# A change to a kernel

A Trainium2 kernel in raw Bass. Each change is traced through the code before it is run; then its result is given, and at the end why.

## The inputs

From the reference program:

~~~python
D_MODEL = 1024
BATCH = 1
SEQ = 256
DEPTH = 1
MIX_WIDTH = D_MODEL
HYENA_WIDTH = MIX_WIDTH // 2
HYENA_ORDER = 2
HYENA_GROUPS = 8
SHORT_CONV_WIDTH = 3
FILTER_EMB_DIM = 33
FILTER_BANDS = (FILTER_EMB_DIM - 1) // 2
FILTER_HIDDEN = 64
DECAY_TARGET = 1e-2
FAST_DECAY_PCT = 0.3
SLOW_DECAY_PCT = 1.5
ATTN_WIDTH = MIX_WIDTH - HYENA_WIDTH
ATTN_HEADS = 4
ATTN_HEAD_DIM = ATTN_WIDTH // (2 * ATTN_HEADS)
Q_BLOCK = 128
HYENA_COLS = (HYENA_ORDER + 1) * HYENA_WIDTH
IN_COLS = HYENA_COLS + 3 * ATTN_WIDTH
N_EXPERTS = 16
EC_CAPACITY_FACTOR = 2
EXPERT_FF = 2816
NORM_EPS = 1e-6
DEPTH_2 = 2
D_FF = 2816
PLE_DIM = 256
CONV_WIDTH = 3
CONV_CH = 512
S5_CH = 512
S5_GROUP = 16
S5_GROUPS = S5_CH // S5_GROUP
S5_STATE = 64
AB_IN = 3 * CONV_CH + S5_CH
N_HEADS = 8
HEAD_DIM = 128
N_KV_HEADS = 2
IDX_HEADS = 8
IDX_DIM = 64
TOPK_MAX = 256
C_SIZES = (N_HEADS * HEAD_DIM, N_KV_HEADS * HEAD_DIM, N_KV_HEADS * HEAD_DIM,
           IDX_HEADS * IDX_DIM, IDX_DIM, IDX_HEADS)
def setup_inputs(seed=0):
    out = dict(first_inputs(seed))
    for name, value in second_inputs(seed + 1).items():
        if name != "x":
            out[name + "_2"] = value
    return out
def setup_inputs(seed=0):
    import zlib
    import numpy as np
    out = dict(_drawn_inputs(seed))
    spreads = {}
    factors = {'filt_freq': 2.883,
     'hyena_norm_g': 3.883,
     'lambda_k1': 3.225,
     'lambda_k2': 2.883,
     'subln_g': 4.519,
     'ffn_norm_g': 4.702,
     'final_norm_g': 8.278,
     's5_lam_re_2': 64.0,
     's5_lam_im_2': 64.0,
     's5_log_dt_2': 64.0,
     's5_b_re_2': 64.0,
     's5_b_im_2': 64.0,
     's5_c_re_2': 64.0,
     's5_c_im_2': 64.0,
     's5_b_glu_2': 64.0,
     's5_w_glu_2': 2.764}
    for name, (base, spread) in spreads.items():
        noise = np.random.default_rng([zlib.crc32(name.encode()), seed]).standard_normal(out[name].shape)
        drawn = base * np.exp(spread * noise) if base else spread * noise
        out[name] = jnp.asarray(drawn.astype(out[name].dtype))
    for name, factor in factors.items():
        out[name] = (out[name] * factor).astype(out[name].dtype)
    return out
~~~

## The kernel

This version passes the check below. Parts that the changes do not touch are left out, as marked.

~~~python
import math
from contextlib import ExitStack
import numpy as np
import concourse.bass as bass
from concourse import mybir
F32 = mybir.dt.float32
F32R = mybir.dt.float32r
I32 = mybir.dt.int32
ALU = mybir.AluOpType
ACT = mybir.ActivationFunctionType
AX = mybir.AxisListType.X
P = 128
S = 256
ST = S // P
D = 1024
DK = D // P
# ... lines 17 to 27 left out
FG = FF // NG
# ... lines 29 to 44 left out
SLOTS = 8
# ... lines 46 to 72 left out
        self.engine = engine
# ... lines 74 to 78 left out
class Ring:
    def __init__(self):
        self.marks = [0] * WIDE
        self.last = [-1] * WIDE
# ... lines 83 to 85 left out
    def slot_of(n):
        if FIRST_WIDE <= n < FIRST_WIDE + WIDE_USES:
            return (n - FIRST_WIDE + FIRST_WIDE % SLOTS) % WIDE
        return n % SLOTS
# ... lines 90 to 94 left out
        self.last[s] = n
# ... lines 96 to 108 left out
def setup(nc, stack):
# ... lines 110 to 113 left out
    at_arena, at_work = SLOTS * SLOT, SLOTS * SLOT + ARENA
    k.ring = place("ring", 0, [P, SLOTS * SLOT], F32)
    k.arena = place("arena", at_arena, [P, ARENA], F32)
    k.work = place("work", at_work, [P, WORK], F32)
    k.w13 = place("w13", at_work, [P, 2, 2, 2, DK, P], F32R)
    k.w2 = place("w2", at_work + 8192, [P, 2, 2, D], F32R)
    k.hsplit = place("hsplit", at_work - PARTS, [P, 2, DK, S], F32R)
    k.hidsplit = place("hidsplit", at_work - PARTS + 4096, [P, 2, 2, S], F32R)
    k.w_low = place("w_low", 0, [P, SLOTS * SLOT // D, DK, P], F32R)
# ... lines 123 to 129 left out
    k.ps = stack.enter_context(nc.psum_tensor("ps", [P, 8, 512], F32))
    k.norms = 0
    k.h_splits = k.w_splits = 0
    made = {}
    def sem(name):
        if name not in made:
            made[name] = stack.enter_context(nc.semaphore(name))
        return made[name]
    k.sem = sem
    k.vector_order, k.pool_order = InOrder(sem("vector_order")), InOrder(sem("pool_order"))
    k.slot_ready = [k.sem(f"slot_ready{i}") for i in range(WIDE)]
    k.ready = lambda n: k.slot_ready[Ring.slot_of(n)]
    k.slot_freed = k.sem("slot_freed")
    k.use = Ring()
    k.passed = {name: k.sem(f"{name}_passed") for name in ENGINES}
    k.x = k.arena[:, X0:X0 + ST * D].rearrange("p (t d) -> p t d", t=ST)
    k.hT = k.arena[:, HT0:HT0 + DK * S].rearrange("p (k s) -> p k s", k=DK)
    k.ident = fix(k, "ident")
    return k
def fix(k, name):
    a, w = FIX[name]
    return k.arena[:, a:a + w]
def slot(k, n, width=SLOT):
    s = Ring.slot_of(n)
    if s >= SLOTS:
        return k.work[:, (s - SLOTS) * SLOT:(s - SLOTS) * SLOT + width]
    return k.ring[:, s * SLOT:s * SLOT + width]
def area(core, at, width, /, **shape):
    return view(core.arena[:, R0 + at:R0 + at + width], **shape)
def work(core, at, width, /, **shape):
    return view(core.work[:, at:at + width], **shape)
def view(v, /, **shape):
    if not shape:
        return v
    names = list(shape)
    return v.rearrange(f"p ({' '.join(names)} z) -> p {' '.join(names)} z", **shape)
def load_slots(k, sync, weights):
    for n, pairs in weights:
        if k.use.freed[n]:
            sync.wait_ge(k.slot_freed, k.use.freed[n])
        for dst, src in pairs:
            sync.dma_start(dst, src).then_inc(k.ready(n), 16)
def range_reduce(step, vector, out, angle, n):
    magic = 12582912.0
    c1 = 6.28125
    c2 = float(np.float32(np.round((2 * math.pi - c1) * 2 ** 21) / 2 ** 21))
    c3 = float(np.float32(2 * math.pi - c1 - c2))
    step(vector.tensor_scalar(n, angle, 1.0 / (2 * math.pi), magic, ALU.mult, ALU.add))
    step(vector.tensor_scalar(n, n, magic, None, ALU.subtract))
    step(vector.scalar_tensor_tensor(out=out, in0=n, scalar=-c1, in1=angle, op0=ALU.mult, op1=ALU.add))
    step(vector.scalar_tensor_tensor(out=out, in0=n, scalar=-c2, in1=out, op0=ALU.mult, op1=ALU.add))
    step(vector.scalar_tensor_tensor(out=out, in0=n, scalar=-c3, in1=out, op0=ALU.mult, op1=ALU.add))
    return vector.tensor_scalar(out, out, 3.1415925, -3.1415925, ALU.min, ALU.max)
def misc(k, a, w):
    b = FIX["misc"][0]
    return k.arena[:, b + a:b + a + w]
# ... lines 186 to 195 stand in the diff
    k.K, k.Kn = K, Kn
    dft_sb = area(k, 5120, 2048)
    k.Fwd = view(dft_sb[:, 0:1024], t=ST)
    k.Inv = view(dft_sb[:, 1024:2048], m=FM)
    tab = work(k, 1024, 1024)
    decay = view(tab, t=ST)
    w3 = work(k, 2048, 2048)
    taps = work(k, 4096, 4096, t=ST, n=4)
    z_sb = work(k, 8192, 256)
    w1, w2 = work(k, 8448, 64), work(k, 8512, 64)
    arg, hid, nrev = work(k, 8576, 256), work(k, 8832, 256), work(k, 9088, 256)
    mag = work(k, 9344, 1024, b=2)
    inv = work(k, 10368, 1024, o=2)
    xn = area(k, 7168, 2048, t=ST)
    plus = [area(k, 7168 + 1024 * o, 1024, t=ST) for o in range(NORD)]
    minus = [work(k, 0, 1024, t=ST), area(k, 9216, 1024, t=ST)]
    pairs_put = sem("pairs_put")
    ones, ones0 = fix(k, "ones"), fix(k, "ones0")
    stat = misc(k, 0, 8)
    filt = fix(k, "filt")
    def load(sync):
        sync.dma_start(k.x, x.rearrange("b (t p) d -> p (b t) d", p=P)).then_inc(x_loaded, 16)
        sync.dma_start(k.arena[:, 0:LOADED], fixed).then_inc(fixed_loaded, 16)
    def scalar(act):
        for dst, src in ((z_sb[0:EMB, :], zT), (w1[0:EMB, :], filt_w1[0]), (w2[0:HID, :], filt_w2[0]),
                         (w3[0:HID, :], filt_w3[0]), (tab, filt_tables), (dft_sb, dft)):
            act.dma_start(dst, src).then_inc(tables_loaded, 16)
        act.wait_ge(square_sum, 1)
        act.activation(stat[:, 2:4], stat[:, 2:4], ACT.Sqrt).then_inc(root, 1)
        for layer in range(2):
            act.wait_ge(sin_arg, layer + 1)
            act.activation(hid[0:HID, :], arg[0:HID, :], ACT.Sin).then_inc(sin_done, 1)
        for i in range(ST * 4):
            act.wait_ge(taps_put, i + 1)
            if i >= 2:
                act.wait_ge(l1_done, i - 1)
            act.activation(mag[:, i % 2, :], taps[:, i // 4, i % 4, :], ACT.Abs).then_inc(abs_done, 1)
    def tensor(pe):
        pe.wait_ge(fixed_loaded, 16)
        pe.wait_ge(normed, 2)
        for b in range(4):
            for j in range(4):
                kk, t = 2 * b + j // 2, j % 2
                last = pe.transpose(k.ps[:, b, j * P:(j + 1) * P], xn[:, t, kk * P:(kk + 1) * P], k.ident)
            last.then_inc(hT_bank, 1)
        pe.wait_ge(tables_loaded, 16 * 6)
        pe.matmul(k.ps[0:HID, 4, 0:S], w1[0:EMB, :], z_sb[0:EMB, :], start=True, stop=True).then_inc(layer_done, 1)
        pe.wait_ge(sin_done, 1)
        pe.matmul(k.ps[0:HID, 5, 0:S], w2[0:HID, :], hid[0:HID, :], start=True, stop=True).then_inc(layer_done, 1)
        pe.wait_ge(sin_done, 2)
        pe.wait_ge(hT_put, DK)
        for i in range(ST * 4):
            t, n = i // 4, i % 4
            if i >= 4:
                pe.wait_ge(taps_put, i - 3)
            pe.matmul(k.ps[:, i % 4, :], hid[0:HID, t * P:(t + 1) * P], w3[0:HID, n * HY:(n + 1) * HY],
                      start=True, stop=True).then_inc(taps_ready, 1)
        for i in range(ST * 4):
            t, n = i // 4, i % 4
            direction, order = n // 2, n % 2
            pe.wait_ge(abs_done, i + 1)
            pe.matmul(k.ps[:, 6 + order, :], ones0 if direction and t == 0 else ones, mag[:, i % 2, :],
                      start=(t == 0 and direction == 0), stop=(t == ST - 1 and direction == 1)).then_inc(l1_done, 1)
# ... lines 259 to 268 left out
    def vector(dve):
# ... lines 270 to 274 left out
        dve.tensor_scalar(stat[:, 2:4], stat[:, 0:2], 1.0 / D, EPS, ALU.mult, ALU.add).then_inc(square_sum, 1)
        dve.wait_ge(root, 1)
        step(dve.reciprocal(stat[:, 4:6], stat[:, 2:4]))
        for t in range(ST):
            dve.tensor_scalar(xn[:, t, :], k.x[:, t, :], stat[:, 4 + t:5 + t], None, ALU.mult).then_inc(normed, 1)
        dve.wait_ge(fixed_loaded, 16)
        for kk in range(DK):
# ... lines 282 to 284 left out
        for layer in range(2):
# ... lines 286 to 288 left out
            range_reduce(step, dve, arg[0:HID, :], arg[0:HID, :], nrev[0:HID, :]).then_inc(sin_arg, 1)
# ... lines 290 to 304 left out
        dve.wait_ge(l1_done, ST * 4)
# ... lines 306 to 318 left out
def projections(k):
    sem = k.sem
# ... lines 321 to 334 left out
    def tensor(pe):
        for c in range(20):
# ... lines 337 to 341 left out
            for kk in range(DK):
                if c == 0:
                    pe.wait_ge(hT_split, kk + 1)
                for n, (i, j) in enumerate(PASSES):
# ... lines 346 to 349 left out
        for t in range(ST):
            for kk in range(DK):
                for n, (i, j) in enumerate(PASSES):
# ... lines 353 to 358 left out
    def scalar(act):
        def high(c):
            if c % 3 == 0:
                act.wait_ge(k.ready(c // 3), 16)
            act.activation(k.w_high[:, c % HIGHS], raw(c), ACT.Copy).then_inc(win_high, 1)
        for kk in range(DK):
            act.activation(k.hT_high[:, kk, :], k.hT[:, kk, :], ACT.Copy).then_inc(hT_high, 1)
# ... lines 366 to 369 left out
        for c in range(20):
# ... lines 371 to 374 left out
            else:
                act.activation(qk[:, c - 12, :], k.ps[:, c % 6, 0:S], ACT.Copy).then_inc(copied, 1)
            high(c + AHEAD)
        for t in range(ST):
            act.wait_ge(column_done, 21 + t)
            act.activation(v[:, t, :], k.ps[:, 6 + t, :], ACT.Copy)
# ... lines 381 to 385 left out
        for kk in range(DK):
# ... lines 387 to 403 left out
def hyena(k):
    sem = k.sem
# ... lines 406 to 465 left out
    def scalar(act):
        for o in range(NORD):
            act.wait_ge(z_turned, o + 1)
            for t in range(ST):
                act.activation(zs[:, t, :], k.ps[:, t, :], ACT.Copy).then_inc(z_put, 1)
# ... lines 471 to 475 left out
    def vector(dve):
        step = k.vector_order.on(dve)
        step(dve.memset(misc(k, 8, 1), EPS))
        for o in range(NORD):
            for h in range(2):
# ... lines 481 to 485 left out
                for i, (a, b) in enumerate(((re, K[:, o, h, :]), (im, K[:, o, 2 + h, :]),
# ... lines 487 to 515 left out
def attention(k, dist, lam_rows):
    sem = k.sem
    dist_loaded, score_done = sem("dist_loaded"), sem("score_done")
# ... lines 519 to 532 left out
    root = m[:, 8:16]
# ... lines 534 to 577 left out
    def scalar(act):
        act.dma_start(dist_sb, dist).then_inc(dist_loaded, 16)
        act.dma_start(lam_sb, lam_rows).then_inc(dist_loaded, 16)
# ... lines 581 to 588 left out
        def output(h):
            act.wait_ge(o_done, h + 1)
            act.activation(oT[:, h, :], k.ps[:, 6 + h % 2, 0:S], ACT.Copy).then_inc(o_put, 1)
# ... lines 592 to 596 left out
        act.activation(root, k.ps[:, 0, 0:8], ACT.Sqrt, scale=1.0 / P, bias=misc(k, 8, 1)).then_inc(at_root, 1)
    def vector(dve):
        step = k.vector_order.on(dve)
        dve.wait_ge(dist_loaded, 32)
# ... lines 601 to 609 left out
            b = h % 2
            if h >= 2:
                dve.wait_ge(a_put, ST * (h - 1))
            for c in range(2):
                dve.wait_ge(score_done, 2 * h + c + 1)
                dve.scalar_tensor_tensor(out=s[:, b, 2 * c:2 * c + 2, :], in0=dist_sb, scalar=-slopes[h] / scale,
                                         in1=k.ps[:, 2 * b + c, :].rearrange("p (t s) -> p t s", t=ST),
                                         op0=ALU.mult, op1=ALU.add).then_inc(score_read, 1)
            dve.wait_ge(score_read, 2 * h + 2)
            step(dve.tensor_reduce(m[:, 8 + 4 * b:12 + 4 * b], s[:, b], AX, ALU.max))
            dve.tensor_scalar(m[:, 8 + 4 * b:12 + 4 * b], m[:, 8 + 4 * b:12 + 4 * b], -scale, None,
                              ALU.mult).then_inc(score_put, 1)
        def combine(h):
            b = h % 2
            r = m[:, 16 + 4 * b:20 + 4 * b]
            dve.wait_ge(exp_done, 4 * h + 4)
            step(dve.reciprocal(r, r))
            step(dve.tensor_scalar(r[:, 2:4], r[:, 2:4], lam, None, ALU.mult))
            for t in range(ST):
                step(dve.tensor_scalar(s[:, b, 2 + t, :], s[:, b, 2 + t, :], r[:, 2 + t:3 + t], None, ALU.mult))
            for t in range(ST):
                dve.scalar_tensor_tensor(out=a[:, b, t, :], in0=s[:, b, t, :], scalar=r[:, t:t + 1],
                                         in1=s[:, b, 2 + t, :], op0=ALU.mult, op1=ALU.subtract).then_inc(a_put, 1)
        def turned(h):
            dve.wait_ge(a_turned, h + 1)
            dve.tensor_copy(aT[:, h % 2], k.ps[:, 4 + h % 2, :].rearrange("p (t s) -> p t s", t=ST)).then_inc(aT_put, 1)
        skewed(HEADS, score, combine, turned)
        dve.wait_ge(at_root, 1)
        step(dve.reciprocal(root, root))
        dve.tensor_copy(rt, root.unsqueeze(2).to_broadcast([P, 8, P])).then_inc(at_inverse, 1)
        for n in range(2):
            dve.wait_ge(inverse_turned, 2 + n + 1)
            dve.scalar_tensor_tensor(out=mixT[:, HC + 2 * n:HC + 2 * n + 2, :], in0=oT[:, 2 * n:2 * n + 2, :],
                                     scalar=m[:, 3:4], in1=k.ps[:, 1 + n, :].rearrange("p (h s) -> p h s", h=2), op0=ALU.mult, op1=ALU.mult)
    return Stage(tensor, scalar, vector)
def mixer_out(k, first, mixT, seed=None):
    out_done = k.sem("out_done")
    def tensor(pe):
        if seed is not None:
            residual(k, pe, seed)
        for n in range(first, first + 3):
            pe.wait_ge(k.ready(n), k.use.mark[n])
        for t in range(ST):
            for half in range(2):
                for kk in range(DK):
                    w = slot(k, first + kk // 3)[:, (kk % 3) * D + half * 512:(kk % 3) * D + (half + 1) * 512]
                    last = pe.matmul(k.ps[:, 2 * t + half, :], mixT[:, kk, t * P:(t + 1) * P], w,
                                     start=(kk == 0 and seed is None), stop=(kk == DK - 1), skip_group_check=True)
                last.then_inc(out_done, 1)
        pe.drain().then_inc(k.slot_freed, 3)
    return out_done, tensor
def routing(k, first_out):
    nc = k.nc
    sem = k.sem
    out_done, out_tensor = mixer_out(k, first_out, k.hT)
    ms_ready, rt_root, h_ready = sem("ms_ready"), sem("ms_root"), sem("rt_h_ready")
# ... lines 666 to 672 stand in the diff
    k.weightT = area(k, 8960, 1024, q=NG)
    k.xin = k.arena[:, HT0:HT0 + 4096].rearrange("p (k c) -> p k c", k=DK)
    wr = area(k, 6144, 128, k=DK)
    logit = area(k, 6272, 32, t=ST)
    aff = area(k, 6304, 32, t=ST)
    affT = area(k, 6336, 256)
    left = area(k, 6592, 256)
    count = area(k, 6848, 256)
    top = area(k, 7104, 32)
    slot_of = area(k, 7136, 32, t=ST)
    pickw = area(k, 7168, 1024, t=ST)
    onesr = area(k, 8192, 256)
    m = misc(k, 10, 30)
    def tensor(pe):
        out_tensor(pe)
        pe.wait_ge(h_ready, 2)
        for b in range(4):
            for j in range(4):
                kk, t = 2 * b + j // 2, j % 2
                last = pe.transpose(k.ps[:, 4 + b, j * P:(j + 1) * P], h[:, t, kk * P:(kk + 1) * P], k.ident)
            last.then_inc(hT_bank, 1)
        pe.wait_ge(router_loaded, 16)
        for kk in range(DK):
            pe.wait_ge(hT_put, DK + kk + 1)
            for t in range(ST):
                last = pe.matmul(k.ps[:, t, 0:NE], k.hT[:, kk, t * P:(t + 1) * P], wr[:, kk, :],
                                 start=(kk == 0), stop=(kk == DK - 1))
        last.then_inc(logits_done, 1)
        pe.wait_ge(aff_ready, 1)
        for t in range(ST):
            last = pe.transpose(k.ps[0:NE, 2, t * P:(t + 1) * P], aff[:, t, :], k.ident)
        last.then_inc(aff_turned, 1)
        pe.wait_ge(slots_ready, 1)
        for t in range(ST):
            last = pe.transpose(k.ps[:, 3, t * NE:(t + 1) * NE], count[0:NE, t * P:(t + 1) * P], k.ident[0:NE, 0:NE])
        last.then_inc(slots_turned, 1)
        pe.wait_ge(pick_ready, 2)
        for kk in range(DK):
            if kk >= 4:
                pe.wait_ge(xin_put, kk - 3)
            for t in range(ST):
                last = pe.matmul(k.ps[:, 4 + kk % 4, :], h[:, t, kk * P:(kk + 1) * P], pick[:, t, :],
                                 start=(t == 0), stop=(t == ST - 1))
            last.then_inc(xin_done, 1)
        pe.wait_ge(weight_ready, 2)
        for q in range(NG):
            for t in range(ST):
                last = pe.transpose(k.ps[:, q // 2, (q % 2) * S + t * P:(q % 2) * S + (t + 1) * P],
                                    pickw[:, t, q * P:(q + 1) * P], k.ident)
            if q % 2:
                last.then_inc(weight_turned, 1)
    def scalar(act):
        act.dma_start(wr, k.w_router[0].rearrange("(k p) e -> p k e", p=P)).then_inc(router_loaded, 16)
        act.wait_ge(ms_ready, 2)
        act.activation(m[:, 2:4], m[:, 2:4], ACT.Sqrt).then_inc(rt_root, 1)
        act.wait_ge(exp_arg, 1)
# ... lines 729 to 731 left out
        for kk in range(DK):
            act.wait_ge(xin_done, kk + 1)
            act.activation(k.xin[:, kk, :], k.ps[:, 4 + kk % 4, :], ACT.Copy,
                           scale=fix(k, "ffn_g")[:, kk:kk + 1]).then_inc(xin_put, 1)
    def vector(dve):
# ... lines 737 to 744 left out
        dve.tensor_scalar(m[:, 2:4], m[:, 0:2], 1.0 / D, EPS, ALU.mult, ALU.add).then_inc(ms_ready, 1)
# ... lines 746 to 750 left out
        for kk in range(DK):
# ... lines 752 to 787 left out
        for q in range(NG):
            dve.wait_ge(weight_turned, q // 2 + 1)
            dve.tensor_copy(k.weightT[:, q, :], k.ps[:, q // 2, (q % 2) * S:(q % 2 + 1) * S])
    return Stage(tensor, scalar, vector)
def experts(k, base, w_gate, w_up, w_down, final_norm_g, stages_before):
    nc = k.nc
    sem = k.sem
    x_ready, gate_up_done, silu_put, hidden_put = sem("ex_x_ready"), sem("gate_up_done"), sem("silu_put"), sem("hidden_put")
    turned, hidT_put, hidT_rest_put, down_done, y_put = sem("ex_turned"), sem("hidT_put"), sem("hidT_rest_put"), sem("down_done"), sem("y_put")
    xe = area(k, 6144, 256, k=DK)
    silu = area(k, 6400, FG)
    hidden = area(k, 6400 + FG, FG)
# ... lines 800 to 835 left out
    def tensor(pe):
        pe.sem_inc(gate_up_done, 1)
        def expert(e, last_one=False):
# ... lines 839 to 851 left out
            pe.wait_ge(hidden_put, e + 1)
            for m in range(FT + 1):
                w = P if m < FT else FR
                last = pe.transpose(k.ps[0:w, 4 + m // 4, (m % 4) * P:(m % 4 + 1) * P], hidden[:, m * P:m * P + w], k.ident)
                if m == 0:
                    last.then_inc(k.slot_freed, 1)
            last = pe.transpose(k.ps[:, 5, 2 * P:3 * P], hidden[:, FG - P:FG], k.ident)
            last.then_inc(turned, 1)
# ... lines 860 to 864 left out
            for n, (first, tiles) in enumerate(DOWN_SLOTS, 2 * DK):
# ... lines 866 to 879 left out
    def scalar(act):
        act.dma_start(k.final_g, final_norm_g.partition_broadcast(P)).then_inc(sem("g_loaded"), 16)
        with act.Fori(0, NE) as e:
            act.wait_ge(gate_up_done, e + 2)
            for half in range(2):
                act.activation(silu[:, half * FH:(half + 1) * FH], k.ps[:, half, 0:FH], ACT.Silu).then_inc(silu_put, 1)
            act.wait_ge(turned, e + 1)
            act.activation(hidT[:, 0:4, :], k.ps[:, 4, :], ACT.Copy).then_inc(hidT_put, 1)
    def vector(dve):
        dve.sem_inc(y_put, 1)
        with dve.Fori(0, NE // NG) as four:
            for i in range(NG):
                for half in range(2):
                    dve.wait_ge(silu_put, four * (2 * NG) + (2 * i + half + 1))
                    last = dve.tensor_tensor(hidden[:, half * FH:(half + 1) * FH], silu[:, half * FH:(half + 1) * FH],
                                             k.ps[:, 2 + half, 0:FH], ALU.mult)
                last.then_inc(hidden_put, 1)
                dve.wait_ge(turned, four * NG + (i + 1))
# ... lines 898 to 906 left out
def weighted_sums(k, pe, parts, done=None):
    for t in range(ST):
        for half in range(2):
            for q in parts:
                last = pe.matmul(k.ps[:, 2 * t + half, :], k.weightT[:, q, t * P:(t + 1) * P],
                                 k.Y[:, q, half * 512:(half + 1) * 512], start=(q == 0), stop=(q == NG - 1),
                                 skip_group_check=True)
            if done:
                last.then_inc(done, 1)
class Turn:
    def __init__(self, k):
        self.k, self.x_put, self.bank = k, k.sem("x_put"), k.sem("x_turned")
    def tensor(self, pe):
        k = self.k
        pe.wait_ge(self.x_put, 2 * ST)
        for b in range(4):
# ... lines 923 to 925 left out
            last.then_inc(self.bank, 1)
    def copy(self, engine, write, banks):
        k = self.k
        for b in banks:
            engine.wait_ge(self.bank, b + 1)
            write(k.hT[:, 2 * b:2 * b + 2, :], k.ps[:, 4 + b, :].rearrange("p (k s) -> p k s", k=2))
    def scalar(self, act):
        self.copy(act, lambda out, src: act.activation(out, src, ACT.Copy), (1, 3))
    def vector(self, dve):
        self.copy(dve, lambda out, src: dve.tensor_copy(out, src), (0, 2))
def experts_combine(k):
    sem = k.sem
    g_loaded, sum_done = sem("g_loaded"), sem("sum_done")
    ms_ready, root, y_put = sem("ms_ready"), sem("ms_root"), sem("y_put")
# ... lines 940 to 947 left out
    def scalar(act):
        act.wait_ge(ms_ready, 3)
        act.activation(m[:, 2:4], m[:, 2:4], ACT.Sqrt).then_inc(root, 1)
        turn.scalar(act)
    def vector(dve):
# ... lines 953 to 959 left out
        dve.tensor_scalar(m[:, 2:4], m[:, 0:2], 1.0 / D, EPS, ALU.mult, ALU.add).then_inc(ms_ready, 1)
        dve.wait_ge(root, 3)
# ... lines 962 to 968 left out
class NormAndTurn:
    def __init__(self, k, sums_done, sums_before, factor):
        sem = k.sem
# ... lines 972 to 974 left out
        self.var_ready, self.root, self.ab_ready = sem("ln_var_ready"), sem("ln_root"), sem("ln_ab_ready")
        self.normed = (sem("ln_normed_0"), sem("ln_normed_1"))
        self.turned = sem("ln_turned")
# ... lines 978 to 980 left out
    def tensor(self, pe):
        k = self.k
        for t in range(ST):
            for half in range(2):
                pe.wait_ge(self.normed[t], 2 * self.u + half + 1)
# ... lines 986 to 988 left out
                last.then_inc(self.turned, 1)
    def copy(self, engine, write, banks):
        k = self.k
        for t, half in banks:
            engine.wait_ge(self.turned, 2 * ST * self.u + 2 * t + half + 1)
            for j in range(4):
                kk = 4 * half + j
                g, b = (fix(k, n)[:, DK * self.u + kk:DK * self.u + kk + 1] for n in ("ln_g", "ln_b"))
                write(k.hT[:, kk, t * P:(t + 1) * P], k.ps[:, 4 + 2 * t + half, j * P:(j + 1) * P], g, b)
    def scalar(self, act):
        k = self.k
        for t in range(ST):
            act.wait_ge(self.var_ready, ST * self.u + t + 1)
            act.activation(self.of(t, 14), self.of(t, 14), ACT.Sqrt).then_inc(self.root, 1)
            if t == 0:
                act.wait_ge(self.ab_ready, self.u + 1)
                for half in range(2):
                    act.activation(k.x[:, 0, half * 512:(half + 1) * 512], k.ps[:, half, :], ACT.Identity,
                                   scale=self.of(0, 15), bias=self.of(0, 16)).then_inc(self.normed[0], 1)
        self.copy(act, lambda out, src, g, b: act.activation(out, src, ACT.Identity, scale=g, bias=b),
                  [(0, 0), (0, 1), (1, 0)])
    def vector(self, dve):
        k = self.k
        step = k.vector_order.on(dve)
        def statistics(t):
            for half in range(2):
                dve.wait_ge(self.sums_done, self.sums_before + 2 * t + half + 1)
                step(dve.bn_stats(self.of(t, 6 * half, 6), k.ps[:, 2 * t + half, :]))
            step(dve.bn_aggr(self.of(t, 12, 2), self.of(t, 0, 12)))
            dve.tensor_scalar(self.of(t, 14), self.of(t, 13), self.factor ** 2, LN_EPS, ALU.mult,
                              ALU.add).then_inc(self.var_ready, 1)
        def scale(t):
            dve.wait_ge(self.root, ST * self.u + t + 1)
            step(dve.reciprocal(self.of(t, 14), self.of(t, 14)))
            step(dve.tensor_scalar(self.of(t, 15), self.of(t, 14), self.factor, None, ALU.mult))
            return dve.tensor_scalar(self.of(t, 16), self.of(t, 12), self.of(t, 15), -1.0, ALU.mult, ALU.mult)
        statistics(0)
        scale(0).then_inc(self.ab_ready, 1)
        statistics(1)
        step(scale(1))
        for half in range(2):
            dve.tensor_scalar(k.x[:, 1, half * 512:(half + 1) * 512], k.ps[:, 2 + half, :], self.of(1, 15), self.of(1, 16),
                              ALU.mult, ALU.add).then_inc(self.normed[1], 1)
        self.copy(dve, lambda out, src, g, b: dve.tensor_scalar(out, src, g, b, ALU.mult, ALU.add), [(1, 1)])
def residual(k, pe, seed):
    for t in range(ST):
        for kk in range(DK):
            pe.matmul(k.ps[:, 2 * t + kk // 4, (kk % 4) * P:(kk % 4 + 1) * P], k.hT[:, kk, t * P:(t + 1) * P], seed,
                      start=(kk % 4 == 0), stop=False, skip_group_check=True)
FC = FF // P
def ffn_weights(k, base, w):
    loads = []
    for c in range(FC):
        k.use.landing(base + c)
        loads.append((base + c, [(slot(k, base + c), w[c])]))
    return loads
def ffn(k, u, base):
    sem = k.sem
    (h_high, h_split, w13_high, w2_high, w13_split, w2_split, pair_done, silu_put, hidden_put,
     hidden_high, hidden_split, sums_done) = (
        sem(f"ffn_{s}") for s in ("h_high", "h_split", "w13_high", "w2_high", "w13_split", "w2_split", "pair_done", "silu_put", "hidden_put", "hidden_high", "hidden_split",
                                  "sums_done"))
# ... lines 1051 to 1056 stand in the diff
    k.h_splits, k.w_splits = h_before + DK, w_before + 2 * FC
    TURNS = FC // SLOTS
    def landed(c, e):
        return e * 16 + k.use.mark[base + c]
    def raw(c, w):
        return slot(k, base + c)[:, w * D:(w + 1) * D].rearrange("p (k f) -> p k f", k=DK)
    def tensor(pe):
        residual(k, pe, fix(k, "seed2"))
        def pair(c, e=0):
            b = c % 2
            for w in range(2):
                pe.wait_ge(w13_split, e * (2 * SLOTS) + (w_before + 2 * c + w + 1))
# ... lines 1069 to 1078 stand in the diff
            pe.wait_ge(hidden_split, e * SLOTS + (before + c + 1))
            for t in range(ST):
                for i, j in ((0, 0), (0, 1), (1, 0)):
                    for half in range(2):
                        last = pe.matmul(k.ps[:, 2 * t + half, :], k.hidsplit[:, b, i, t * P:(t + 1) * P],
                                         k.w2[:, b, j, half * 512:(half + 1) * 512], start=False, stop=False,
                                         skip_group_check=True)
                if c == FC - 1 and t == 0:
                    last.then_inc(sums_done, 2)
            last.then_inc(k.slot_freed, 1)
        pair(0)
        with pe.Fori(0, TURNS) as e:
            for c in range(SLOTS):
                pair(c + 1, e)
                down(c, e)
        for c in range(TURNS * SLOTS, FC):
            if c + 1 < FC:
                pair(c + 1)
            down(c)
        pe.drain().then_inc(sums_done, 2)
        norm.tensor(pe)
    def scalar(act):
        def pair_high(c, w, e=0):
            if w == 0:
                act.wait_ge(k.ready(base + c), landed(c, e))
            act.activation(k.w13[:, c % 2, w, 0], raw(c, w), ACT.Copy).then_inc(w13_high, 1)
        def down_high(c, e=0):
            if c:
# ... lines 1107 to 1114 stand in the diff
            act.activation(k.hidsplit[:, c % 2, 0], hidden[:, c % 2, :], ACT.Copy).then_inc(hidden_high, 1)
            if c + 2 < FC:
                pair_high(c + 2, 1, e)
            if c + 1 < FC:
                down_high(c + 1, e)
        for kk in range(DK):
            act.activation(k.hsplit[:, 0, kk, :], k.hT[:, kk, :], ACT.Copy).then_inc(h_high, 1)
            if kk == 0:
                pair_high(0, 0)
                pair_high(0, 1)
        down_high(0)
        pair_high(1, 0)
        pair_high(1, 1)
        with act.Fori(0, TURNS) as e:
            for c in range(SLOTS):
                chunk(c, e)
        for c in range(TURNS * SLOTS, FC):
            chunk(c)
        norm.scalar(act)
    def vector(dve):
        def pair_low(c, w, e=0):
            dve.wait_ge(w13_high, e * (2 * SLOTS) + (w_before + 2 * c + w + 1))
            dve.tensor_tensor(k.w13[:, c % 2, w, 1], raw(c, w), k.w13[:, c % 2, w, 0].bitcast(F32),
                              ALU.subtract).then_inc(w13_split, 1)
        def down_low(c, e=0):
            dve.wait_ge(w2_high, e * SLOTS + (before + c + 1))
# ... lines 1141 to 1149 stand in the diff
            dve.tensor_tensor(k.hidsplit[:, c % 2, 1], hidden[:, c % 2, :], k.hidsplit[:, c % 2, 0].bitcast(F32),
                              ALU.subtract).then_inc(hidden_split, 1)
            if c + 2 < FC:
                pair_low(c + 2, 1, e)
            if c + 1 < FC:
                down_low(c + 1, e)
        for kk in range(DK):
            dve.wait_ge(h_high, h_before + kk + 1)
            dve.tensor_tensor(k.hsplit[:, 1, kk, :], k.hT[:, kk, :], k.hsplit[:, 0, kk, :].bitcast(F32),
                              ALU.subtract).then_inc(h_split, 1)
            if kk == 0:
                pair_low(0, 0)
                pair_low(0, 1)
        down_low(0)
        pair_low(1, 0)
        pair_low(1, 1)
        with dve.Fori(0, TURNS) as e:
            for c in range(SLOTS):
                chunk(c, e)
        for c in range(TURNS * SLOTS, FC):
            chunk(c)
        norm.vector(dve)
    return Stage(tensor, scalar, vector)
def conv_s5(k, base, s5_params):
    sem = k.sem
    n_glu, n_out = base + 8, base + 9
    names = ("gate_put", "param_loaded", "exp1", "exp_arg", "mag_put", "bc_ready", "bc_turned", "bc_put", "input_done", "v_parts", "v_put", "w_put", "s_put", "s_put_dve", "y_done",
             "gelu_arg", "z_put", "glu_done", "sig_put", "yb_put")
    q = {s: sem(f"s5_{s}") for s in names}
    B = {"column_done": 22, "copied": 8, "sin_arg": 2, "sin_done": 2}
    q.update({s: sem(s) for s in B})
    mixT = area(k, 0, 2048, c=DK)
    u = area(k, 2048, 1024, q=4)
    z = area(k, 3072, 1024, q=4)
    par = area(k, 4096, 1072)
    re_im = par[:, 0:48].rearrange("p (n i) -> p n i", n=3)
    b_in = par[:, 48:560].rearrange("p (n i c) -> p n i c", n=2, i=16)
    c_in = par[:, 560:1072].rearrange("p (n q s) -> p n q s", n=2, q=4)
    bT = area(k, 5168, 1024, n=2, q=4)
    cT = area(k, 6192, 1024, n=2, q=4)
    small = area(k, 7216, 16 * 16, n=16)
    wide = area(k, 7472, 1024)
    cosT, sinT = work(k, 0, 4096, i=16), work(k, 4096, 4096, i=16)
    m1, m2 = work(k, 8192, 1024), work(k, 9216, 1024)
    prods = [work(k, 8192, 2048, n=4, i=2), work(k, 10240, 2048, n=4, i=2), area(k, 8704, 2048, n=4, i=2)]
    conv_w = fix(k, "conv_w2")
    def phases(j):
        return cosT[:, 2 * j:2 * j + 2, :], sinT[:, 2 * j:2 * j + 2, :]
    ORDER = [c for j in range(4) for c in (j, 8 + j, 4 + j)] + [12, 13, 14, 15]
    def tensor(pe):
        for n in range(base, base + 8):
            pe.wait_ge(k.ready(n), k.use.mark[n])
        for i, c in enumerate(ORDER):
            if i >= 6:
                pe.wait_ge(q["copied"], B["copied"] + i - 5)
# ... lines 1205 to 1227 left out
        def outputs(j):
            pe.wait_ge(q["s_put"], 2 * (j + 1))
            pe.wait_ge(q["s_put_dve"], 2 * (j + 1))
            for i in range(2):
                tile = 2 * j + i
                r = 32 * (tile % 4)
                for at, (n, part) in enumerate(((0, 1), (0, 3), (1, 0), (1, 2))):
# ... lines 1235 to 1257 left out
    def scalar(act):
# ... lines 1259 to 1263 left out
        act.wait_ge(q["sin_arg"], B["sin_arg"] + 1)
        act.activation(small[:, 4, :], small[:, 4, :], ACT.Sin).then_inc(q["sin_done"], 1)
        act.activation(small[:, 5, :], small[:, 5, :], ACT.Sin).then_inc(q["sin_done"], 1)
        for i, c in enumerate(ORDER):
            act.wait_ge(q["column_done"], B["column_done"] + i + 1)
            if c >= 12:
                act.activation(u[:, c - 12, :], k.ps[:, i % 6, 0:S], ACT.Copy).then_inc(q["copied"], 1)
            else:
                if i >= 3:
                    act.wait_ge(q["gate_put"], i // 3)
                act.activation(z[:, i % 3, :], k.ps[:, i % 6, 0:S], ACT.Copy).then_inc(q["copied"], 1)
        for n in range(4):
            act.wait_ge(q["bc_turned"], n + 1)
            act.activation((bT if n < 2 else cT)[:, n % 2], k.ps[:, 6, :].rearrange("p (q c) -> p q c", q=4),
                           ACT.Copy).then_inc(q["bc_put"], 1)
# ... lines 1279 to 1285 left out
    def vector(dve):
# ... lines 1287 to 1297 left out
        dve.tensor_scalar(sm(5), sm(5), -1.0, math.pi / 2, ALU.mult, ALU.add).then_inc(q["sin_arg"], 1)
# ... lines 1299 to 1303 left out
        dve.wait_ge(q["sin_done"], B["sin_done"] + 2)
# ... lines 1305 to 1327 left out
        for n, src in enumerate((t3, t4)):
# ... lines 1329 to 1382 left out
        def turn_back(j):
# ... lines 1384 to 1388 left out
            for n, (x, y) in enumerate(((bre, c), (bim, sn), (bim, c), (bre, sn))):
# ... lines 1390 to 1416 left out
    def gpsimd(pool):
# ... lines 1418 to 1423 left out
        for j in range(8):
# ... lines 1425 to 1428 left out
            for n, phase in enumerate((sn, c)):
# ... lines 1430 to 1432 left out
def ple(k, u, base, out=None):
    sem = k.sem
    proj_done, gate_done, sig_put, part_put, turned, x_put, stored = (
        sem(f"ple_{s}") for s in ("proj_done", "gate_done", "sig_put", "part_put", "turned", "x_put", "stored"))
    before = 2 * ST * u
# ... lines 1438 to 1446 left out
    def tensor(pe):
# ... lines 1448 to 1455 left out
        for kk in range(DK):
            pe.wait_ge(h_split, h_before + kk + 1)
            pe.wait_ge(w_split, w_before + kk + 1)
            for t in range(ST):
                for half in range(2):
                    for n, (i, j) in enumerate(((0, 0), (0, 1), (1, 0))):
                        last = pe.matmul(k.ps[:, 2 * t + half, :], k.hsplit[:, i, kk, t * P:(t + 1) * P],
# ... lines 1463 to 1466 left out
        for i in range(4):
            t, half = i // 2, i % 2
            pe.wait_ge(sig_put, before + i + 1)
            if out is None:
                pe.wait_ge(part_put, before + i + 1)
# ... lines 1472 to 1475 left out
            last.then_inc(turned, 1)
        pe.drain().then_inc(k.slot_freed, 4)
    def scalar(act):
        for kk in range(DK):
            act.activation(k.hsplit[:, 0, kk, :], k.hT[:, kk, :], ACT.Copy).then_inc(h_high, 1)
            if kk % 3 == 0:
                act.wait_ge(k.ready(base + kk // 3), k.use.mark[base + kk // 3])
            act.activation(w_parts(kk)[0], raw(kk), ACT.Copy).then_inc(w_high, 1)
        for i in range(4):
            act.wait_ge(gate_done, before + i + 1)
            act.activation(sig[:, i, :], k.ps[:, i, :], ACT.Sigmoid).then_inc(sig_put, 1)
        if out is not None:
            for i in range(4):
                t, cols = i // 2, slice((i % 2) * 512, (i % 2 + 1) * 512)
                act.wait_ge(x_put, before + i + 1)
                act.dma_start(out[0, t * P:(t + 1) * P, cols], k.x[:, t, cols]).then_inc(stored, 16)
            act.wait_ge(stored, 16 * 4)
    def vector(dve):
        for kk in range(DK):
            dve.wait_ge(h_high, h_before + kk + 1)
            dve.tensor_tensor(k.hsplit[:, 1, kk, :], k.hT[:, kk, :], k.hsplit[:, 0, kk, :].bitcast(F32),
# ... lines 1497 to 1499 left out
        for i in range(4):
            dve.wait_ge(sig_put, before + i + 1)
            dve.wait_ge(proj_done, before + i + 1)
            dve.tensor_tensor(sig[:, i, :], sig[:, i, :], k.ps[:, 4 + i, :], ALU.mult).then_inc(part_put, 1)
        for i in range(4):
            t, half = i // 2, i % 2
            dve.wait_ge(turned, before + i + 1)
# ... lines 1507 to 1509 left out
            else:
                dve.wait_ge(part_put, before + i + 1)
# ... lines 1512 to 1514 left out
def sparse_attention(k, base, causal, positions):
    sem = k.sem
    n_out = base + C_SLOTS
    names = ("loaded", "rope_done", "turned",
             "turned_act", "turned_dve", "index_done", "relu_put", "relu_used")
    q = {s: sem(f"dsa_{s}") for s in names}
    B = {"column_done": 38, "copied": 24, "sin_arg": 3, "sin_done": 4, "score_done": 2 * HEADS, "score_read": 2 * HEADS, "score_put": HEADS, "exp_done": 4 * HEADS, "p_put": ST * HEADS,
# ... lines 1522 to 1569 left out
    def tensor(pe):
        for n in range(C_SLOTS):
            if n >= 4:
                pe.wait_ge(q["copied"], B["copied"] + 2 * (n - 3))
            for kk in range(DK):
# ... lines 1575 to 1578 left out
                for t in range(ST):
                    for at, (i, j) in enumerate(((0, 0), (0, 1), (1, 0))):
# ... lines 1581 to 1587 left out
        for i, (_, at) in enumerate(BLOCKS):
# ... lines 1589 to 1591 left out
            if i % 2 or i == len(BLOCKS) - 1:
                last.then_inc(q["turned"], 1)
# ... lines 1594 to 1633 left out
    def scalar(act):
        act.dma_start(causal_sb, causal).then_inc(q["loaded"], 16)
        act.dma_start(pos_i, positions).then_inc(q["loaded"], 16)
        def high(n):
            act.wait_ge(k.ready(base + n), k.use.mark[base + n])
            for half in range(2):
                rows = slice(4 * half, 4 * half + 4)
                act.activation(w_part(n, 0)[:, rows], by_chunk(slot(k, base + n), n)[:, rows], ACT.Copy).then_inc(w_high, 1)
        for kk in range(DK):
            act.activation(k.c_hT_high[:, kk, :], k.hT[:, kk, :], ACT.Copy).then_inc(h_high, 1)
# ... lines 1644 to 1646 left out
        for n in range(2):
            act.wait_ge(q["sin_arg"], B["sin_arg"] + n + 1)
            act.activation(trig[:, n], arg[:, n], ACT.Sin).then_inc(q["sin_done"], 1)
        PLACES = ((0, 1280, pr, 0, 1.0), (1280, 1536, v, 0, 1.0), (1536, 1536 + W + ID, pr, WIDE, 1.0),
                  (1536 + W + ID, C_IN, wi, 0, IH ** -0.5 * ID ** -0.5))
        for i in range(ST * C_SLOTS):
            n, t = i // 2, i % 2
            act.wait_ge(q["column_done"], B["column_done"] + i + 1)
            for c0, c1, to, at, factor in PLACES:
                a0, a1 = max(c0, C_TILE * n), min(c1, C_TILE * (n + 1))
                if a0 < a1:
                    last = act.activation(to[:, t, at + a0 - c0:at + a1 - c0], k.ps[:, i % 8, a0 - FIRST[n]:a1 - FIRST[n]],
                                          ACT.Copy, scale=factor)
# ... lines 1660 to 1662 left out
        for b in (1, 3, 5, 7):
            act.wait_ge(q["turned"], b + 1)
            for j in range(2):
                if 2 * b + j < len(BLOCKS):
                    last = act.activation(BLOCKS[2 * b + j][0], k.ps[:, b, j * S:(j + 1) * S], ACT.Copy)
# ... lines 1668 to 1679 left out
        def output(h):
            act.wait_ge(q["o_done"], B["o_done"] + h + 1)
            act.activation(mixT[:, h, :], k.ps[:, 4 + h % 2, 0:S], ACT.Copy).then_inc(q["o_put"], 1)
        skewed(QH, exponentials, None, output)
        norm.scalar(act)
    def vector(dve):
# ... lines 1686 to 1692 left out
        for kk in range(DK):
# ... lines 1694 to 1705 left out
        dve.tensor_scalar(arg[:, 1], arg[:, 1], -1.0, math.pi / 2, ALU.mult, ALU.add).then_inc(q["sin_arg"], 2)
        dve.wait_ge(q["sin_done"], B["sin_done"] + 2)
# ... lines 1708 to 1723 left out
        for b in (0, 2, 4, 6):
            dve.wait_ge(q["turned"], b + 1)
# ... lines 1726 to 1764 left out
        def turned(h):
# ... lines 1766 to 1768 left out
        skewed(QH, weights, normalise, turned)
# ... lines 1770 to 1843 left out
def program(nc, t, out):
    with ExitStack() as stack:
# ... lines 1846 to 1856 left out
        stages = [first, projections(k), hyena(k), attention(k, t["dist"], t["lam_rows"]), routing(k, n_out)]
# ... lines 1858 to 1862 left out
        with nc.Block() as block:
# ... lines 1864 to 1871 left out
            def _(pe):
                for i, stage in enumerate(stages):
# ... lines 1874 to 1876 left out
            def _(act):
                for i, stage in enumerate(stages):
# ... lines 1879 to 1881 left out
            def _(dve):
                for i, stage in enumerate(stages):
# ... lines 1884 to 1886 left out
            def _(pool):
                for i, stage in enumerate(stages):
                    stage.gpsimd(pool)
                    meet(k, "gpsimd", pool, i)
def constants():
# ... lines 1892 to 1909 left out
    dist = np.abs(np.arange(S)[:, None] - np.arange(S)[None, :]).astype(f32)
# ... lines 1911 to 1915 left out
    return {
        "dft": np.concatenate([tiles(fwd), tiles(inv)], 1),
        "filt_tables": tiles(decay),
        "zT": np.ascontiguousarray(z.T), "dist": tiles(dist).reshape(P, ST, S),
# ... lines 1920 to 1927 left out
def laid_out(a):
# ... lines 1929 to 1933 left out
    for i, n in enumerate(("filt_b1", "filt_b2", "filt_freq")):
        filt[:HID, i] = a[n][0]
    parts = dict(c)
    parts.update(attn_g=by_channel(a["attn_norm_g"]), conv_w=by_channel(a["conv_w"]), conv_b=by_channel(a["conv_b"]),
                 skip=by_channel(a["hyena_skip"]), hy_g=by_channel(a["hyena_norm_g"]), subln_g=by_channel(a["subln_g"]),
                 ffn_g=by_channel(a["ffn_norm_g"]), filt=filt, conv_w2=by_channel(a["conv_w_2"]),
                 s5_d=by_channel(a["s5_d_2"]), b_glu=by_channel(a["s5_b_glu_2"]),
                 ln_g=by_channel(a["ln_g_2"]), ln_b=by_channel(a["ln_b_2"]))
# ... lines 1942 to 1945 left out
    for n in ("dft", "filt_tables", "zT", "dist"):
# ... lines 1947 to 1969 left out
~~~

## The check

Each version is built for the chip and then run in the instruction-level simulator with its race detector on. The run must end, and the outputs must be finite and agree with the reference within bounds. A version can fail by a data race, a semaphore race, a deadlock, NaN or inf, wrong values, a read of memory that it has not written, or a refusal by the build. The simulator fills memory that was never written with NaN and refuses most reads of bytes that still belong to an earlier tile.

## Change 1, to the kernel above

~~~diff
--- before.py
+++ after.py
@@ -186,10 +186,10 @@
 def filters(k, x, fixed, dft, filt_tables, filt_w1, filt_w2, filt_w3, zT):
     sem = k.sem
     x_loaded, fixed_loaded, tables_loaded = sem("x_loaded"), sem("fixed_loaded"), sem("tables_loaded")
-    ones_set, square_sum, root, normed = sem("ones_set"), sem("ms_ready"), sem("ms_root"), sem("normed")
-    turned, sin_arg, sin_done = sem("turned"), sem("sin_arg"), sem("sin_done")
+    square_sum, root, normed = sem("ms_ready"), sem("ms_root"), sem("normed")
+    sin_arg, sin_done = sem("sin_arg"), sem("sin_done")
     layer_done, taps_ready, taps_put = sem("layer_done"), sem("taps_ready"), sem("taps_put")
-    abs_done, l1_done, l1_inverse = sem("abs_done"), sem("l1_done"), sem("l1_inverse")
+    abs_done, l1_done = sem("abs_done"), sem("l1_done")
     freq_ready, freq_put, hT_put, hT_bank = sem("freq_ready"), sem("freq_put"), sem("hT_put"), sem("hT_bank")
     K = area(k, 0, 4096, o=NORD, m=FM)
     Kn = area(k, 4096, 1024, o=NORD)
@@ -666,7 +666,7 @@
     hT_bank, hT_put, logits_done = sem("hT_bank"), sem("hT_put"), sem("logits_done")
     exp_arg, aff_exp, aff_ready, aff_turned = sem("exp_arg"), sem("aff_exp"), sem("aff_ready"), sem("aff_turned")
     slots_ready, slots_turned, pick_ready, weight_ready = sem("slots_ready"), sem("slots_turned"), sem("pick_ready"), sem("weight_ready")
-    weight_turned, weight_put, xin_done, xin_put = sem("weight_turned"), sem("weight_put"), sem("xin_done"), sem("xin_put")
+    weight_turned, xin_done, xin_put = sem("weight_turned"), sem("xin_done"), sem("xin_put")
     router_loaded = sem("router_loaded")
     h = area(k, 2048, 2048, t=ST)
     pick = area(k, 4096, 1024, t=ST)
@@ -1051,6 +1051,9 @@
     norm = NormAndTurn(k, sums_done, 2 * ST * u, 0.5)
     silu = area(k, 0, 2 * S, n=2)
     hidden = area(k, 2 * S, 2 * S, n=2)
+    sums = area(k, 4 * S, 2 * S, n=2)
+    rest_put, sum_put = sem("ffn_rest_put"), sem("ffn_sum_put")
+    bank = lambda c, w: 4 + 2 * (c % 2) + w
     assert R0 + 3072 <= ARENA - PARTS
     before = FC * u
     h_before, w_before = k.h_splits, k.w_splits
@@ -1069,10 +1072,11 @@
                 for kk in range(DK):
                     if c == 0 and w == 0:
                         pe.wait_ge(h_split, h_before + kk + 1)
-                    for n, (i, j) in enumerate(((0, 0), (0, 1), (1, 0))):
-                        last = pe.matmul(k.ps[:, 4 + c % 4, w * S:(w + 1) * S], k.w13[:, b, w, i, kk, :],
-                                         k.hsplit[:, j, kk, :], start=(kk == 0 and n == 0), stop=(kk == DK - 1 and n == 2))
-            last.then_inc(pair_done, 1)
+                    pe.matmul(k.ps[:, bank(c, w), :], k.w13[:, b, w, 0, kk, :], k.hsplit[:, :, kk, :],
+                              start=(kk == 0), stop=False, skip_group_check=True)
+                    last = pe.matmul(k.ps[:, bank(c, w), 0:S], k.w13[:, b, w, 1, kk, :], k.hsplit[:, 0, kk, :],
+                                     start=False, stop=(kk == DK - 1), skip_group_check=True)
+                last.then_inc(pair_done, 1)
         def down(c, e=0):
             b = c % 2
             pe.wait_ge(w2_split, e * SLOTS + (before + c + 1))
@@ -1107,8 +1111,11 @@
                 act.wait_ge(k.slot_freed, e * SLOTS + (base + c - 1))
             act.activation(k.w2[:, c % 2, 0], slot(k, base + c)[:, 2 * D:3 * D], ACT.Copy).then_inc(w2_high, 1)
         def chunk(c, e=0):
-            act.wait_ge(pair_done, e * SLOTS + (before + c + 1))
-            act.activation(silu[:, c % 2, :], k.ps[:, 4 + c % 4, 0:S], ACT.Silu).then_inc(silu_put, 1)
+            for w in range(2):
+                act.wait_ge(pair_done, e * (2 * SLOTS) + (2 * (before + c) + w + 1))
+                act.activation(sums[:, w, :], k.ps[:, bank(c, w), S:2 * S], ACT.Copy).then_inc(rest_put, 1)
+            act.wait_ge(sum_put, e * (2 * SLOTS) + (2 * (before + c) + 1))
+            act.activation(silu[:, c % 2, :], sums[:, 0, :], ACT.Silu).then_inc(silu_put, 1)
             if c + 2 < FC:
                 pair_high(c + 2, 0, e)
             act.wait_ge(hidden_put, e * SLOTS + (before + c + 1))
@@ -1141,9 +1148,12 @@
             dve.tensor_tensor(k.w2[:, c % 2, 1], slot(k, base + c)[:, 2 * D:3 * D], k.w2[:, c % 2, 0].bitcast(F32),
                               ALU.subtract).then_inc(w2_split, 1)
         def chunk(c, e=0):
+            for w in range(2):
+                dve.wait_ge(rest_put, e * (2 * SLOTS) + (2 * (before + c) + w + 1))
+                dve.tensor_tensor(sums[:, w, :], sums[:, w, :], k.ps[:, bank(c, w), 0:S], ALU.add).then_inc(sum_put, 1)
             dve.wait_ge(silu_put, e * SLOTS + (before + c + 1))
-            dve.tensor_tensor(hidden[:, c % 2, :], silu[:, c % 2, :], k.ps[:, 4 + c % 4, S:2 * S],
-                              ALU.mult).then_inc(hidden_put, 1)
+            dve.wait_ge(sum_put, e * (2 * SLOTS) + (2 * (before + c) + 2))
+            dve.tensor_tensor(hidden[:, c % 2, :], silu[:, c % 2, :], sums[:, 1, :], ALU.mult).then_inc(hidden_put, 1)
             if c + 2 < FC:
                 pair_low(c + 2, 0, e)
             dve.wait_ge(hidden_high, e * SLOTS + (before + c + 1))
~~~

### Trace

1. Hunks in order.
   - `filters`: drops `ones_set`, `turned` and `l1_inverse`, and their `sem(...)` calls.
   - `routing`: drops `weight_put`.
   - `ffn` head: adds `sums` = area 1024..1536, semaphores `ffn_rest_put` and `ffn_sum_put`, and `bank(c, w)` = 4 + 2*(c%2) + w.
   - `pair`: three 256-column matmuls per kk become one of 512 columns and one of 256; `pair_done` rises once per w.
   - ACT `chunk`: two Copies of columns 256:512 into `sums`; Silu now reads `sums[:, 0]`.
   - DVE `chunk`: two adds of columns 0:256 into `sums`; the multiply reads `sums[:, 1]`.

2. Is a dropped name still used? The printed `filters` bodies for load, scalar and tensor use none of the three. The printed vector part uses `square_sum`, `root`, `normed`, `sin_arg` and `l1_done`. Lines 259 to 268, 290 to 304 and 306 to 318 are left out, so use there cannot be excluded. In `routing`, the last DVE loop copies to `k.weightT` with no increment, and the scalar and tensor parts printed have no `weight_put` wait. Lines 752 to 787 are unseen. Removing a handle removes no wait or increment by itself. `sem(name)` creates on demand, so another stage that asks for "turned" still gets one. At most four go and two come, so the semaphore count grows by at most two if other stages create the dropped names.

3. Arithmetic of `pair`. The stationary operand `k.w13[:, b, w, 0, kk, :]` is W high. The moving operand `k.hsplit[:, :, kk, :]` is [128, 2, 256], high then low, 512 columns. Bank columns 0:256 receive Wh·Hh and 256:512 receive Wh·Hl. The second matmul adds Wl·Hh into 0:256. These are the same three products as (0,0), (0,1), (1,0). The Copy plus add gives the whole sum, for w=0 the gate and for w=1 the up product.

4. Do the flags keep the partial sums? For w=0, kk=0, the first matmul has `start=True`, which per the Trainium skill's PSUM page clears the written bits of the whole 2 KiB bank in the written quadrants, then overwrites all 512 columns and sets their bits. The narrow matmul has `start=False` and accumulates on columns 0:256. At kk=1 both accumulate, and likewise at kk=7. No second `start=True` falls in that bank, because w=1 uses another bank. Columns 256:512 never get a stop; the same page says `last_mm` behaves as 0x0, and `skip_group_check=True` is on both calls.

5. Operand rules. Output 512 fp32 fills one bank exactly, the limit for one matmul. The moving pattern has partition dim 0 and then steps of 2048 and 1 elements inside the partition, within the row of `hsplit`. Output is written as [128, 512] against a moving [128, 2, 256]. Would the builder demand equal shapes? The Trainium skill does not say. Element counts agree, and the printed `act.activation(hidT[:, 0:4, :], k.ps[:, 4, :], ...)` shows grouping differences accepted for ACT only. This leaves a small residue. `hsplit` and `w13` are F32R tiles written through that dtype, as before. The DVE add takes one PSUM and one SBUF input, legal; the multiply has both inputs in SBUF at partition 0. ACT reads PSUM and writes SBUF fp32.

6. Counts. FC = 22, `SLOTS` = 8, so TURNS = 2 and the tail is 16..21. With u=0: chunk 0 waits `pair_done` 1 and 2. In turn e=1, c=3 (real chunk 11): 16 + 6 + 1 = 23 and 24; PE has given 2*11 = 22 from chunks 0..10, then 23 for w=0 and 24 for w=1. Chunk 21 waits 43 and 44, the final value. For u=1, `before` = 22 gives 45 for the first. `rest_put` and `sum_put` follow the same formula, two rises per chunk each. Each semaphore is raised by one engine only (PE, ACT, DVE), in its queue order, so a value names one instruction.

7. Bank parity. Chunks 0, 2, ... use banks 4 and 5; odd chunks use 6 and 7. Inside `Fori` c runs 0..7 plus `pair(8, e)`, and 8 per turn preserves parity: real chunk 8 gives bank 4 whether written as c=8, e=0 or c=0, e=1. `down` stays on 0 to 3.

8. May `pair(c+2)` overwrite a bank still being read? PE waits `w13_split` for (c+2, 0), raised by `pair_low(c+2, 0)`. On DVE that stands after the multiply, which follows `dve.wait_ge(sum_put, ... + 2)`, so both adds have completed. Each add waited on `rest_put`, so both ACT Copies have completed too. For c=0: sum_put 2, then pair_low(2,0), w13_split `w_before` + 5, then PE writes bank 4. Both w banks are free at that point. For c=21 in the tail no pair follows; `norm.tensor` writes banks 4 to 7 only after `normed`, behind `sums_done`, behind `hidden_split` of chunk 21.

9. Same-bank collisions between two engines? ACT reads bank 4 columns 256:512 after PE's last matmul there (`pair_done` 1), while PE may be on bank 5. DVE reads bank 4 after `rest_put` 1, while ACT may be on bank 5. DVE reaches bank 5 only after `rest_put` 2. PE on pair 1 uses 6 and 7. No two engines share a bank at once.

10. `sums` has one buffer per w, not per chunk. ACT's Copy of chunk c+1 overwrites both. Row 1 is read by DVE's multiply of chunk c; row 0 by ACT's Silu. ACT in chunk c waits `hidden_put` before + c + 1 before the `hidsplit` Copy, thus after that multiply, which had itself waited on `silu_put`. Both old readers are finished. Within a chunk, Silu reads row 0 after `sum_put` 2(before+c)+1, the in-place add; DVE's second add touches row 1 only. The multiply's read-after-write on its own engine is covered by the explicit wait, which the Vector page's warning requires.

11. Were weight rewrites protected by the old single `pair_done`? `pair_high(c+2, 0)` overwrites `w13[:, c%2, 0, 0]` after ACT has waited for w=0 and w=1, so all matmuls of pair c are done. DVE's low writes follow `rest_put` of both w.

12. Deadlock? Chunk 0: PE pair(0) raises 1, 2; ACT copies; DVE, past `down_low(0)` and pair_low(1, ...), adds; ACT runs Silu; DVE multiplies; ACT goes on. DVE needs nothing ACT issues later. pair(1) needs w13_split `w_before` + 3 and `w_before` + 4, issued before the loop. pair(c+1) needs `pair_low(c+1, 1)`, issued in chunk c-1. The chain advances.

13. Space: `sums` ends at R0+1536, below the asserted R0+3072, and starts where `hidden` ends (1024). The statistics address of `NormAndTurn` is unseen; even if it overlapped, its first write waits for `sums_done`, after chunk 21's reads of `sums`.

14. Weighing. No fault follows from the printed lines. The riskiest new access is the rewrite of a pair bank two chunks later, closed by the `rest_put` and `sum_put` waits ahead of `pair_low(c + 2, 0, e)`. Residual doubt is a dropped name in unseen lines or a shape refusal for the 3-D moving operand. The forecast is a pass.

Verdict before the run: it passes the check (chance of passing: 87 in 100).

### Result

The version passed the check. It also gave the right result on a Trainium2 chip.

## Why change 1 passed

A near version failed with a data race:

~~~text
PsumBankConflict: PSUM bank conflict (core 0): DVE READ(ps) and the earlier PE WRITE(ps) both use PSUM bank 4, partitions 0-31, and nothing orders them: the earlier instruction is PE instruction #4442 and engine DVE is only synchronized with PE instructions through #4410.
Prior Instruction I-2106 :  PE Matmult out=[dt.float32@ps_set+2048:[[4096, 128], [1, 256]]] in=[dt.float32r@hsplit_54_set+1792:[[4096, 128], [1, 256]], dt.float32r@w13_52_set+1920:[[8192, 128], [1, 128]]] start_tensor_calc=False stop_tensor_calc=True tile_size=(128, 128) tile_position=(0, 0)  update:S[ffn_pair_done]++1
[cut]
~~~

From that version to this one:

~~~diff
--- before.py
+++ after.py
@@ -187,8 +187,8 @@
     sem = k.sem
     x_loaded, fixed_loaded, tables_loaded = sem("x_loaded"), sem("fixed_loaded"), sem("tables_loaded")
-    ones_set, square_sum, root, normed = sem("ones_set"), sem("ms_ready"), sem("ms_root"), sem("normed")
-    turned, sin_arg, sin_done = sem("turned"), sem("sin_arg"), sem("sin_done")
+    square_sum, root, normed = sem("ms_ready"), sem("ms_root"), sem("normed")
+    sin_arg, sin_done = sem("sin_arg"), sem("sin_done")
     layer_done, taps_ready, taps_put = sem("layer_done"), sem("taps_ready"), sem("taps_put")
-    abs_done, l1_done, l1_inverse = sem("abs_done"), sem("l1_done"), sem("l1_inverse")
+    abs_done, l1_done = sem("abs_done"), sem("l1_done")
     freq_ready, freq_put, hT_put, hT_bank = sem("freq_ready"), sem("freq_put"), sem("hT_put"), sem("hT_bank")
     K = area(k, 0, 4096, o=NORD, m=FM)
@@ -667,5 +667,5 @@
     exp_arg, aff_exp, aff_ready, aff_turned = sem("exp_arg"), sem("aff_exp"), sem("aff_ready"), sem("aff_turned")
     slots_ready, slots_turned, pick_ready, weight_ready = sem("slots_ready"), sem("slots_turned"), sem("pick_ready"), sem("weight_ready")
-    weight_turned, weight_put, xin_done, xin_put = sem("weight_turned"), sem("weight_put"), sem("xin_done"), sem("xin_put")
+    weight_turned, xin_done, xin_put = sem("weight_turned"), sem("xin_done"), sem("xin_put")
     router_loaded = sem("router_loaded")
     h = area(k, 2048, 2048, t=ST)
@@ -1053,5 +1053,5 @@
     hidden = area(k, 2 * S, 2 * S, n=2)
     sums = area(k, 4 * S, 2 * S, n=2)
-    rest_put, sum_put = sem("dist_loaded"), sem("dist")
+    rest_put, sum_put = sem("ffn_rest_put"), sem("ffn_sum_put")
     bank = lambda c, w: 4 + 2 * (c % 2) + w
     assert R0 + 3072 <= ARENA - PARTS
~~~

The new hand-over is where it could break. PE fills `bank(c, 0)`, ACT copies columns 256:512, and DVE adds columns 0:256. DVE never waits on `pair_done`; its only order behind PE runs through `rest_put`, which ACT raises after `act.wait_ge(pair_done, ...)`. That holds because `rest_put, sum_put = sem("ffn_rest_put"), sem("ffn_sum_put")` names semaphores that start at 0 and that no other printed line raises.

The near version used `sem("dist_loaded")`. `sem` returns an existing semaphore for a known name, and `attention` had raised that one by 16 twice, to 32. For chunk 0, `dve.wait_ge(rest_put, ...)` asks for 1 with `before` = 0, so it passed before any ACT Copy.

The message fits. DVE reads bank 4 with nothing behind PE #4442, whose output at element 2048 is bank 4 and whose weights at offset 1920 are w=0, low part, kk=7: the narrow last matmul, which raises `ffn_pair_done`. The DVE instruction is not printed; likely it is the w=0 add of an even chunk. The PSUM page says two engines may not use one bank and quadrant at once. That waits count absolute values on shared names comes from the code.

The trace in hindsight. Step 9 decided it: DVE reads bank 4 only after `rest_put`, itself behind `pair_done`; steps 8, 10 and 12 close reuse and progress. Step 6 carried the real risk in one sentence, "Each semaphore is raised by one engine only", without testing whether the two new names were already in use. That they are new rests partly on left-out lines; the printed ones show no other use. The passing run settles the doubt of step 5 on the [128, 2, 256] moving operand against a [128, 512] output, and that of step 2 on the dropped names in unseen lines. Step 13 leaned on unseen statistics addresses, but closed them by order.

To carry over. When a change adds semaphores through a by-name lookup and waits on absolute counts, check that each name is unused elsewhere or that the waits add its earlier total, above all where it is the only link between a PE write and a DVE read of one PSUM bank.
